# A change to a kernel

A Trainium2 kernel in raw Bass. Each change is traced through the code before it is run; then its result is given, and at the end why.

## The inputs

From the reference program:

~~~python
D_MODEL = 2048
BATCH = 1
SEQ = 256
DEPTH = 1
MLA_HEADS = 8
QK_NOPE = 128
QK_ROPE = 64
V_HEAD = 128
Q_LORA = 512
KV_LORA = 512
ROPE_THETA = 10000.0
SWA_Q_HEADS = 16
SWA_KV_HEADS = 2
SWA_GROUP = SWA_Q_HEADS // SWA_KV_HEADS
SWA_HEAD_DIM = 64
WINDOW = 128
BLOCK = 128
REL_BUCKETS = 32
REL_MAX_DIST = 128
MLP_HIDDEN = 4 * D_MODEL
EPS = 1e-6
MLA_WIDTH = MLA_HEADS * V_HEAD
SWA_WIDTH = SWA_Q_HEADS * SWA_HEAD_DIM
MIX_WIDTH = MLA_WIDTH + SWA_WIDTH
SWA_KV_WIDTH = SWA_KV_HEADS * SWA_HEAD_DIM
IN_WIDTH = Q_LORA + KV_LORA + QK_ROPE + SWA_WIDTH + 2 * SWA_KV_WIDTH
IN_SPLIT_POINTS = (
    Q_LORA,
    Q_LORA + KV_LORA,
    Q_LORA + KV_LORA + QK_ROPE,
    Q_LORA + KV_LORA + QK_ROPE + SWA_WIDTH,
    Q_LORA + KV_LORA + QK_ROPE + SWA_WIDTH + SWA_KV_WIDTH,
)
N_MEM = 256
D_MIX = D_MODEL
D_DELTA = D_MIX // 2
D_CONV = D_MIX - D_DELTA
DN_HEADS = 8
DN_HEAD_DIM = D_DELTA // DN_HEADS
DN_CONV_W = 4
DN_CHUNK = 64
CF_CONV_W = 31
XA_HEADS = 4
def setup_inputs(seed=0):
    out = dict(first_inputs(seed))
    for name, value in second_inputs(seed + 1).items():
        if name != "x":
            out[name + "_2"] = value
    return out
def setup_inputs(seed=0):
    import zlib
    import numpy as np
    out = dict(_drawn_inputs(seed))
    spreads = {}
    factors = {'q_a_norm': 6.762,
     'kv_a_norm': 4.733,
     'sinks': 5.742,
     'norm_mix_g_2': 3.559,
     'dn_norm_g_2': 8.0,
     'cf_dw_b_2': 3.141,
     'cf_ln_g_2': 19.651,
     'cf_ln_b_2': 19.602,
     'norm_xa_g_2': 8.0,
     'norm_mem_g_2': 8.0,
     'norm_mlp_g_2': 12.626,
     'norm_final_g_2': 8.004}
    for name, (base, spread) in spreads.items():
        noise = np.random.default_rng([zlib.crc32(name.encode()), seed]).standard_normal(out[name].shape)
        drawn = base * np.exp(spread * noise) if base else spread * noise
        out[name] = __import__('jax').numpy.asarray(drawn.astype(out[name].dtype))
    for name, factor in factors.items():
        out[name] = (out[name] * factor).astype(out[name].dtype)
    return out
~~~

## The kernel

This version passes the check below. Parts that the changes do not touch are left out, as marked.

~~~python
from contextlib import ExitStack
import numpy as np
import concourse.bass as bass
from concourse import mybir
P = 128
F32 = mybir.dt.float32
F32R = mybir.dt.float32r
BF16 = mybir.dt.bfloat16
I32 = mybir.dt.int32
ALU = mybir.AluOpType
ACT = mybir.ActivationFunctionType
AX = mybir.AxisListType.X
ADD, SUB, MUL, MAX, MIN = ALU.add, ALU.subtract, ALU.mult, ALU.max, ALU.min
# ... lines 14 to 16 left out
D = 2048
KT = D // P
# ... lines 19 to 23 left out
NW = 3
NR = 4
LEVELS = (1, 2, 4, 8, 16, 32, 64)
CONST_COLS = {}
def constants():
    i = np.arange(P)[:, None]
    j = np.arange(P)[None, :]
    bounds = [0] + list(range(1, 17)) + [int(np.ceil(16 * 2.0 ** (3 * t / 16))) for t in range(1, 16)] + [3e38]
# ... lines 32 to 54 left out
class Queue:
    def __init__(self, prog, name):
        self.prog, self.name, self.ops, self.seen = prog, name, [], {}
    def do(self, fn, waits=(), sig=None, inc=1):
        for w in flat(waits):
            name, value = w
            if self.seen.get(name, 0) < value:
                self.seen[name] = value
                self.ops.append((None, name, value))
        tok = None
        if sig is not None:
            assert self.prog.owner.setdefault(sig, self.name) == self.name
            self.prog.count[sig] = self.prog.count.get(sig, 0) + inc
            tok = (sig, self.prog.count[sig])
        self.ops.append((fn, sig, inc))
        return tok
def flat(ws):
# ... lines 72 to 76 left out
    for w in ws:
        yield from flat(w)
# ... lines 79 to 102 left out
class Stage:
    def __init__(self, p, name):
        self.p, self.name = p, name
    def act(self, out, in_, func, *w, **kw):
        return self.p.act.do(lambda e: e.activation(out, in_, func, **kw), w, self.name + "_a")
    def tt(self, out, a, b, op, *w):
        return self.p.dve.do(lambda e: e.tensor_tensor(out, a, b, op), w, self.name + "_v")
    def ptt(self, out, a, b, op, *w):
        return self.p.pool.do(lambda e: e.tensor_tensor(out, a, b, op), w, self.name + "_g")
    def ts(self, out, a, s1, op0, *w, s2=None, op1=None):
        if op1 is None:
            return self.p.dve.do(lambda e: e.tensor_scalar(out, a, s1, None, op0), w, self.name + "_v")
        return self.p.dve.do(lambda e: e.tensor_scalar(out, a, s1, s2, op0, op1), w, self.name + "_v")
    def stt(self, out, a, s, b, op0, op1, *w, accum_out=None):
        return self.p.dve.do(lambda e: e.scalar_tensor_tensor(out, a, s, b, op0, op1, accum_out=accum_out),
                             w, self.name + "_v")
    def red(self, out, a, op, *w):
        return self.p.dve.do(lambda e: e.tensor_reduce(out, a, AX, op), w, self.name + "_v")
    def copy(self, out, a, *w):
        return self.p.dve.do(lambda e: e.tensor_copy(out, a), w, self.name + "_v")
    def pred(self, out, mask, data, *w):
        return self.p.dve.do(lambda e: e.copy_predicated(out, mask, data), w, self.name + "_v")
    def recip(self, out, a, *w):
        return self.p.dve.do(lambda e: e.reciprocal(out, a), w, self.name + "_v")
    def vset(self, out, c, *w):
        return self.p.dve.do(lambda e: e.memset(out, c), w, self.name + "_v")
    def mm(self, out, l, r, *w, start=True, stop=True, sig=True):
        return self.p.pe.do(lambda e: e.matmul(out, l, r, start=start, stop=stop), w,
                            self.name + "_t" if sig else None)
    def tr(self, out, a, ident, *w, sig=True):
        return self.p.pe.do(lambda e: e.transpose(out, a, ident), w, self.name + "_t" if sig else None)
class Banks:
    def __init__(self, aps):
        self.aps, self.ready = aps, [(i, []) for i in range(len(aps))]
    def get(self):
        i, toks = self.ready.pop(0)
        return i, self.aps[i], toks
    def free(self, i, *toks):
        self.ready.append((i, list(toks)))
def rr(*gens):
    gens = list(gens)
    while gens:
        for g in list(gens):
            if next(g, "end") == "end":
                gens.remove(g)
        yield
# ... lines 149 to 157 stand in the diff
    at = [base]
    def place(name, shape, dt, offset=None):
        n = int(np.prod(shape[1:])) * (2 if dt == BF16 else 4)
# ... lines 161 to 165 left out
    Wt, _ = place("Wt", [P, NW, 2048], F32)
    WH, _ = place("WH", [P, NR, 1024], F32R)
    WL, _ = place("WL", [P, NR, 1024], F32R)
    XT, xt0 = place("XT", [P, 2, KT, 256], F32R)
    HT, ht0 = place("HT", [P, 2, KT, 256], F32R)
    H, h0 = place("H", [P, 2, D], F32)
    ncc = A["consts"].shape[1]
    CST, _ = place("CST", [P, ncc], F32)
    COL1, _ = place("COL1", [P, 128], F32)
    COL2, _ = place("COL2", [P, 3], F32)
    DNW, _ = place("DNW", [P, 96], F32)
    CFW, _ = place("CFW", [P, 248], F32)
    IDB, _ = place("IDB", [P, P], BF16)
    RBB, _ = place("RBB", [P, 3, 64], BF16)
    SINK, _ = place("SINK", [P, 16], F32)
    ALOG, _ = place("ALOG", [P, 16], F32)
    CS, _ = place("CS", [P, 2, 2, 32], F32)
    SM, _ = place("SM", [P, 576], F32)
    JK, _ = place("JK", [P, 512], F32)
# ... lines 185 to 191 left out
    def arena(name, shape, off, dt=F32):
        return place(name, shape, dt, ar0 + off)[0]
# ... lines 194 to 205 left out
    def dma(q, o, i, *w, sig):
        return q.do(lambda e: e.dma_start(o, i), w, sig, 16)
    plan, order = [], []
    def add_gemm(key, W, kts, chunks, segs=None):
# ... lines 210 to 213 left out
        for ci, ka, kb in segs:
# ... lines 215 to 217 left out
            c0, w = chunks[ci]
            for k0 in range(kts[0] + ka, kts[0] + kb, 4):
                plan.append((W, k0, c0, w))
# ... lines 221 to 225 left out
    bg = []
    def pump():
        for g in list(bg):
            if next(g, "end") == "end":
                bg.remove(g)
    def finish_bg():
        while bg:
            pump()
    def load(i):
        if i >= len(plan):
            return
        W, k0, c0, w = plan[i]
        src = W[k0 * P:(k0 + 4) * P, c0:c0 + w].rearrange("(t p) n -> p t n", p=P)
        dst = Wt[:, i % NW, 0:4 * w].rearrange("p (t n) -> p t n", t=4)
        if i < NW:
            for h in range(2):
                load_tok[(i, h)] = dma(p.sync, dst[:, 2 * h:2 * h + 2, :], src[:, 2 * h:2 * h + 2, :],
                                       sig=f"wfirst{i}{h}")
            return
        t = dma(p.sync, dst, src, split_tok[2 * (i - NW) + 1], sig=f"wload{i % NW}")
        load_tok[(i, 0)] = load_tok[(i, 1)] = t
    def split_to(n):
        while state["split"] <= min(n, 2 * len(plan) - 1):
# ... lines 249 to 254 left out
            a = st_w.act(hi, src, ACT.Copy, load_tok[(slot, h)], free)
# ... lines 256 to 260 left out
    def gemm(key, X, xtok, evac):
# ... lines 262 to 265 left out
        for ci, ka, kb, first, last_seg in segs:
            c0, w = chunks[ci]
# ... lines 268 to 272 left out
            for k2 in range(ka, kb, 2):
# ... lines 274 to 276 left out
                for kt in (k2, k2 + 1):
                    while xtok[kt] is None:
                        assert bg
# ... lines 280 to 294 left out
            if last_seg:
                gfree[gs] = evac(ci, c0, w, [G[gs][tb][:, 0:w] for tb in range(2)], tok)
# ... lines 297 to 305 left out
    add_gemm("w_out", A["w_out"], (0, KT), cols(0, D),
             [(0, 8, 16), (1, 8, 16), (0, 0, 8), (1, 0, 8), (2, 0, 16), (3, 0, 16)])
    def plan_mlp(tag, up, down):
        add_gemm(tag + "u0", up, (0, KT), up_chunks[0])
        for e in range(8):
            if e < 7:
                add_gemm(f"{tag}u{e + 1}", up, (0, KT), up_chunks[e + 1])
            add_gemm(f"{tag}d{e}", down, (8 * e, 8 * e + 8), cols(0, D))
# ... lines 314 to 316 left out
    add_gemm("xk", A["xa_wk_2"], (0, KT), cols(0, D))
# ... lines 318 to 394 left out
    def gen_prep():
        yield from gen_loads()
# ... lines 397 to 422 left out
    def newton(st, r, x, t, scale, *w):
        a = st.ts(x, x, scale, MUL, w, s2=EPS, op1=ADD)
        b = st.stt(t, r, -0.5, r, MUL, MUL, w)
        b = st.tt(t, t, x, MUL, a, b)
        return st.stt(r, t, 1.5, r, ADD, MUL, b)
    jk = [None]
    def rsqrt_of(st, rs, ss, lv, scale, *w):
        a = st.act(lv, ss, ACT.Ln, w, t_c, scale=scale, bias=cst("eps"))
        a = st.act(rs, lv, ACT.Exp, a, scale=-0.5)
        return newton(st, rs, ss, lv, scale, a)
    def square_sum(st, src, dst, *w):
        jk[0] = st.act(JK[:, 0:src.shape[-1]], src, ACT.Square, w, jk[0], accum_out=dst)
        return jk[0]
    class Norm:
        def __init__(self, name, src, kts, gain, dst, done, row_gain=None, squared=False):
            self.st, self.src, self.kts, self.gain, self.dst, self.done = Stage(p, name), src, kts, gain, dst, done
            self.n, self.row_gain, self.squared = kts // 4, row_gain, squared
            self.sums = [small(2 * self.n).rearrange("p (b c) -> p b c", b=2) for _ in range(1 + (row_gain is not None))]
            self.ss, self.lv, self.rs, self.r1 = (small(2) for _ in range(4))
            self.sq, self.seen, self.tok = [], 0, None
        def chunk(self, c, toks, dfree=None):
            st, src = self.st, [self.src(tb, c) for tb in range(2)]
            while not gains(self.gain):
                yield
            t_gain = gains(self.gain)
            if self.row_gain is not None:
                row, t_row = self.row_gain
                for tb in range(2):
                    a = square_sum(st, src[tb], self.sums[1][:, tb, c:c + 1], toks[tb])
                    self.sq.append(a)
                    toks[tb] = st.tt(src[tb], src[tb], row[:, c * 512:(c + 1) * 512], MUL, toks[tb], a, t_row)
            for pr in range(2):
                bi, bk, bf = banks.get()
                for q in range(2):
                    for tb in range(2):
                        o = (2 * pr + q) * P
                        t = st.tr(bk[:, q * 256 + tb * P:q * 256 + (tb + 1) * P], src[tb][:, o:o + P], ident, toks[tb],
                                  bf, t_c, sig=(q == 1 and tb == 1))
                k0 = 4 * c + 2 * pr
                for kt in (k0, k0 + 1):
                    h = st.act(self.dst(0, kt), bk[:, (kt - k0) * 256:(kt - k0 + 1) * 256], ACT.Copy, t, dfree, t_gain,
                               scale=g1(self.gain, kt))
                for kt in (k0, k0 + 1):
                    self.done[kt] = st.stt(self.dst(1, kt), bk[:, (kt - k0) * 256:(kt - k0 + 1) * 256],
                                           g1(self.gain, kt), self.dst(0, kt).bitcast(F32), MUL, SUB, h, dfree, t_gain)
                banks.free(bi, self.done[k0 + 1], h)
                if pr == 0:
                    yield
            for tb in range(2):
                self.sq.append(square_sum(st, src[tb], self.sums[0][:, tb, c:c + 1], toks[tb]))
            self.seen += 1
            if self.seen == self.n:
                yield
                self.tok = self.scale()
            yield
        def scale(self):
            st, scale = self.st, 1.0 / (self.kts * P)
            if self.row_gain is not None:
                a = st.red(self.ss, self.sums[1], ADD, self.sq)
                b = rsqrt_of(st, self.r1, self.ss, self.lv, scale, a)
                a = st.red(self.ss, self.sums[0], ADD, b)
                for _ in range(2):
                    a = st.tt(self.ss, self.ss, self.r1, MUL, a)
                a = rsqrt_of(st, self.rs, self.ss, self.lv, scale, a)
                return st.tt(self.rs, self.rs, self.r1, MUL, a)
            a = st.red(self.ss, self.sums[0], ADD, self.sq)
            a = rsqrt_of(st, self.rs, self.ss, self.lv, scale, a)
            if self.squared:
                a = st.tt(self.r1, self.rs, self.rs, MUL, a)
            return a
        def ready(self):
            while self.tok is None:
                assert bg
                pump()
            return self.tok
    def h_chunk(tb, c):
        return H[:, tb, c * 512:(c + 1) * 512]
# ... lines 500 to 503 left out
    def split2(st, hi, lo, src, *w):
        a = st.act(hi, src, ACT.Copy, *w)
# ... lines 506 to 508 left out
    turn_in = chain(*(n_in.chunk(c, [t_x[c], t_x[c]]) for c in range(4)))
# ... lines 510 to 512 left out
    bg.append(turn_in)
# ... lines 514 to 527 left out
    def gen_angles():
        st = Stage(p, "rope0")
        ang, n, nh, nl, r, c = (RT[:, i // 2, (i % 2) * 128:(i % 2) * 128 + 64].rearrange("p (b k) -> p b k", b=2)
                                for i in range(6))
        for tb in range(2):
            a = st.ts(ang[:, tb, :], cst("inv"), PF[:, tb:tb + 1], MUL, t_pf, t_c, t_c2)
        a = st.ts(n, ang, float(1.0 / TWO_PI), MUL, a, s2=MAGIC, op1=ADD)
        a = st.ts(n, n, MAGIC, SUB, a)
        a = st.ts(nh, n, 1.0 / 4096.0, MUL, a, s2=MAGIC, op1=ADD)
        a = st.ts(nh, nh, MAGIC, SUB, a, s2=4096.0, op1=MUL)
        a = st.tt(nl, n, nh, SUB, a)
        yield
        src = ang
        for cc in (C1, C2, C3):
            for part in (nh, nl):
                a = st.stt(r, part, -cc, src, MUL, ADD, a)
                src = r
        a = st.ts(r, r, 3.1415925, MIN, a, s2=-3.1415925, op1=MAX)
        b = st.ts(c, r, float(np.pi / 2), ADD, a)
        d = st.ts(ang, c, float(np.pi), ALU.is_gt, b, s2=-float(TWO_PI), op1=MUL)
        d = st.tt(c, c, ang, ADD, d)
        d = st.ts(c, c, 3.1415925, MIN, d, s2=-3.1415925, op1=MAX)
        st.act(CS[:, 1, :, :], r, ACT.Sin, a)
        t_cs[0] = st.act(CS[:, 0, :, :], c, ACT.Sin, d)
        p.act.do(lambda e: e.preload_act_table_set("natural_log_exp_and_others"))
# ... lines 553 to 559 stand in the diff
        c = st.ts(TMP[:, 0, :], PF[:, 130:258], -1.0, MUL, s2=PF[:, 1:2], op1=ADD)
        b = st.pred(ND[:, 1, :], cst("ge").bitcast(I32), TMP[:, 0, :], b, c, t_c2)
        a = st.ts(ND[:, :, :], ND[:, :, :], 0.0, MAX, a, b)
        yield
# ... lines 564 to 566 left out
        def above(k, *w):
            blk, hf = todo[k]
            nd = ND[:, blk, hf * 64:hf * 64 + 64].unsqueeze(2).to_broadcast([P, 64, 33])
            thr = cst("bounds").unsqueeze(1).to_broadcast([P, 64, 33])
            return st.tt(CC[:, :, :], nd, thr, ALU.is_ge, a, w)
        def onehot(c, free):
            return st.tt(OH[:, :, :], CC[:, :, 0:32], CC[:, :, 1:33], SUB, c, free)
        c = above(0)
# ... lines 575 to 580 stand in the diff
                bi, bk, bf = banks.get()
                bb = bk.bitcast(BF16)
                for g in range(8):
                    k0 = (g2 * 8 + g) * 4
                    t = st.tr(bb[:, g * P:(g + 1) * P], OH[:, k0:k0 + 4, :].rearrange("p k j -> p (k j)"),
                              IDB[:, :], o, bf, t_idb, sig=(g == 7))
                e = st.act(OHT[:, g2, :], bb, ACT.Copy, t, oht_free)
# ... lines 588 to 593 left out
            for g2 in range(2):
# ... lines 595 to 604 left out
                if blk == 0:
                    e = st.tt(dst, src, cst("negq")[:, k0:k0 + 32].unsqueeze(2).to_broadcast([P, 32, 16]), ADD, t)
                else:
                    e = st.act(dst, src, ACT.Copy, t)
# ... lines 609 to 615 left out
    def ev_win(ci, c0, w, acc, tok):
        st = Stage(p, "evwin")
        res = []
        ci = (ci + 2) % 5
        for tb in range(2):
            dst = PC[:, tb, c0:c0 + w] if ci < 2 else PS[:, tb, c0 - 1024:c0 - 1024 + w]
            pre = n_in.ready()
            e = (st.act(dst, acc[tb], ACT.Copy, tok, pre, scale=n_in.rs[:, 0:1]) if tb == 0
                 else st.ts(dst, acc[tb], n_in.rs[:, 1:2], MUL, tok, pre))
# ... lines 625 to 631 stand in the diff
                lambda part, kt, o=4 * ci: CT[:, part, o + kt, :], tok_c[ci])
           for ci, nm in enumerate(("q_a_norm", "kv_a_norm"))]
    Q = inht("Q", [P, 2, 1536], 0)
# ... lines 635 to 645 left out
    def rope(x1, x2, nh, *w):
        c, sn = (CS[:, i, :, :].unsqueeze(2).to_broadcast([P, 2, nh, 32]) for i in range(2))
# ... lines 648 to 651 left out
        return st2.tt(x2, t[2], t[3], ADD, a)
    def gen_swa():
        st = st3
        while (4, 1) not in tok_p or n_in.tok is None:
            yield
        hfree = [tok_x, n_in.sq]
        kr = PS[:, :, 0:64].unsqueeze(2)
# ... lines 659 to 661 left out
        for tb in range(2):
# ... lines 663 to 667 left out
        for tb in range(2):
            for g in range(2):
                src = PS[:, tb, 1088 + 64 * g:1152 + 64 * g].unsqueeze(1).to_broadcast([P, 2, 64])
# ... lines 671 to 676 left out
        t_k = st.act(KTD[:, :, :].rearrange("p g t -> p (g t)"), bk, ACT.Copy, t, hfree)
# ... lines 678 to 680 left out
        for pr in range(4):
# ... lines 682 to 687 left out
            t_q[pr] = st.act(QST[:, 2 * pr:2 * pr + 2, :].rearrange("p a t -> p (a t)"), bk, ACT.Copy, t, hfree)
# ... lines 689 to 691 left out
        for _ in rr(swa_heads(0, t_q, t_k), swa_heads(1, t_q, t_k)):
            yield
        t_swa[0] = [tok_y[13], tok_y[15]]
    def swa_heads(par, t_q, t_k):
        st = Stage(p, f"swa{par}")
        mx, ms, es, sm_, rd = (small(8) for _ in range(5))
        s_free = pt_free = t_free = None
        PTS = PTS2[par]
        spare = [t_cols, t_rbb, t_pf, t_col0, t_bias[0], [n_in.sq, tok_x]]
        if par:
            for _ in range(4):
# ... lines 703 to 705 left out
        for hg in (par, par + 2):
            g = hg // 2
            ready = []
            for i in range(4):
# ... lines 710 to 716 left out
                a = st.stt(sb[:, 0, i, :], bk[:, 0:128], 0.125, BIAS[:, h, 0, :], MUL, ADD, t, spare, s_free)
                b = st.stt(sb[:, 1, i, :], bk[:, 128:256], 0.125, BIAS[:, h, 1, :], MUL, ADD)
                c = st.stt(TMP[:, par, :], bk[:, 256:384], 0.125, BIAS[:, h, 1, :], MUL, ADD, t_free)
# ... lines 720 to 724 left out
            sk = SINK[:, 4 * hg:4 * hg + 4].unsqueeze(1).to_broadcast([P, 2, 4])
# ... lines 726 to 729 left out
            b = st.ts(mx, mx, -1.0, MUL, a)
# ... lines 731 to 734 left out
                e1.append(st.act(v[:, i, :], v[:, i, :], ACT.Exp, b, bias=mx[:, i:i + 1], accum_out=sm_[:, i:i + 1]))
                if i % 4 == 3:
                    yield
# ... lines 738 to 743 stand in the diff
                bi, bk, bf = banks.get()
                for i in range(4):
                    t = st.tr(bk[:, i * P:(i + 1) * P], sb[:, tb, i, :], ident, n, bf, sig=(i == 3))
                for i in range(2):
                    bv = bk[:, 256 * i:256 * i + 256].rearrange("p (h q) -> p h q", h=2)
                    if tb == 0:
                        ev.append(st.act(PTS[i][:, :, 0, :], bv, ACT.Copy, t, pt_free, spare))
                    else:
                        for j, mk in ((1, "gt"), (2, "le")):
                            ev.append(st.tt(PTS[i][:, :, j, :], bv, cst(mk).unsqueeze(1).to_broadcast([P, 2, P]), MUL, t,
# ... lines 754 to 782 left out
    def ev_tok(key):
        st = Stage(p, "ev" + key)
        c, isq = int(key[-1]), key[0] == "q"
        dst, norm = (Q, n_c[0]) if isq else (KV, n_c[1])
        def evac(ci, c0, w, acc, tok):
            res = []
# ... lines 789 to 791 left out
            for tb in range(2):
                d = dst[:, tb, c0:c0 + w]
                res.append(st.act(d, acc[tb], ACT.Copy, w_, scale=norm.rs[:, 0:1]) if tb == 0
                           else st.ts(d, acc[tb], norm.rs[:, 1:2], MUL, w_))
            (tok_q if isq else tok_kv)[c] = res
            if isq:
                bg.insert(0, gen_rope(c))
            return res
# ... lines 800 to 807 left out
    def gen_mla(h):
        st = Stage(p, f"mla{h % 6}")
        u = h % 6
        B = HB[u]
        mx, nm, sm_, rd = (small(2) for _ in range(4))
# ... lines 813 to 816 left out
        last = [t_swa[0], n_c[0].tok, n_c[1].tok, tok_c, hb_free[u]]
        tq, tkv = [tok_q[(192 * h) // 512], tok_q[hq]], tok_kv[h // 2]
        bi, bk, bf = banks.get()
        for tb in range(2):
            st.tr(bk[:, tb * P:(tb + 1) * P], Q[:, tb, 192 * h:192 * h + 128], ident, bf, tq, sig=False)
        for tb in range(2):
            t = st.tr(bk[0:64, 256 + tb * P:256 + (tb + 1) * P], Q[:, tb, 192 * h + 128:192 * h + 192], ident,
                      t_rope[hq], sig=(tb == 1))
        e1 = st.act(B["QN"][:, :], bk[:, 0:256], ACT.Copy, t, last)
        e3 = st.act(B["QR"][0:64, :], bk[0:64, 256:512], ACT.Copy, t, last)
        banks.free(bi, e3)
        bi, bk, bf = banks.get()
        for tb in range(2):
# ... lines 830 to 839 left out
        a = st.stt(pp[:, 0:128], bk[:, 0:128], SC, cst("negq"), MUL, ADD, t, last)
        b = st.stt(pp[:, 128:384], bk[:, 128:384], SC, CST[:, a0:a0 + 256], MUL, ADD)
# ... lines 842 to 844 left out
        c = st.ts(nm, mx, -1.0, MUL, a, b)
# ... lines 846 to 850 left out
        a = st.ts(pp[:, 0:128], pp[:, 0:128], rd[:, 0:1], MUL, c)
        b = st.ts(pp[:, 128:384], pp[:, 128:384], rd[:, 1:2], MUL, c)
# ... lines 853 to 856 left out
        e = st.act(B["PT"][:, :], bk[:, 0:384], ACT.Copy, t, last)
# ... lines 858 to 867 left out
    bg.append(chain(gen_prep(), gen_bias(), gen_swa()))
    t_win[0] = gemm("w_in", xt, tok_x, ev_win)
    for key in QKV:
        if key == "q2":
            bg.extend(gen_mla(i) for i in range(8))
# ... lines 873 to 876 left out
    t_hx = dma(p.sync, H[:, :, :], x_v, t_swa[0], sig="ld_x")
    def ev_h(name, norm=None, scaled=None):
        st = Stage(p, name)
        def evac(ci, c0, w, acc, tok):
            res = []
            for tb in range(2):
                d = H[:, tb, c0:c0 + w]
                if scaled is None:
                    res.append(st.tt(d, d, acc[tb], ADD, tok, t_hx))
                else:
                    res.append(st.stt(d, d, scaled.r1[:, tb:tb + 1], acc[tb], MUL, ADD, tok, scaled.tok))
            if norm is not None:
                bg.append(norm.chunk(ci, list(res)))
            return res
# ... lines 891 to 896 left out
    def mlp(tag, norm, X, HB_, ev_last):
# ... lines 898 to 902 left out
        st = Stage(p, f"hid{tag}")
# ... lines 904 to 906 left out
        def turn(u, e, ci, toks, free):
            b = e % 2
            for pr in range(2):
                bi, bk, bf = banks.get()
                for i in range(2):
                    for tb in range(2):
                        c = (2 * pr + i) * P
                        t = st.tr(bk[:, i * 256 + tb * P:i * 256 + (tb + 1) * P], U2[:, u, tb, c:c + P], ident, toks,
# ... lines 915 to 922 left out
        def ev_up(e):
            free = hid_free[e % 2]
            tok_hid[e % 2][:] = [None] * 8
            def evac(ci, c0, w, acc, tok):
                u = n[0] % 3
                n[0] += 1
                toks, res = [], []
                for tb in range(2):
                    r = st.act(U[:, u, tb, :], acc[tb], ACT.Relu, tok, u_free[u], norm.ready(),
                               scale=norm.r1[:, tb:tb + 1])
                    s = st.stt(U2[:, u, tb, :], acc[tb], 0.0, U[:, u, tb, :], MAX, MUL, r, u_free[u])
                    toks.append(s)
                    res.append(s)
                bg.append(turn(u, e, ci, toks, free))
                return res
# ... lines 938 to 946 left out
    MEM = arena("MEM", [P, 2, D], 40960)
    FN = arena("FN", [P, D], 0)
    m_v = A["mem_2"].rearrange("a (b p) n -> p (a b) n", p=P)
    t_fn = dma(p.sync, FN[:, :], A["final_norm"].partition_broadcast(P), t_wo, sig="ld_fn")
    t_mem = dma(p.sync, MEM[:, :, :], m_v, t_wo, sig="ld_mem")
# ... lines 952 to 956 left out
    bg.append(chain(*(n_mem.chunk(c, [t_mem, t_mem], t_hid) for c in range(4))))
# ... lines 958 to 960 left out
    AC = arena("AC", [P, 8, 256], 21504)
# ... lines 962 to 974 left out
    LNA = arena("LNA", [P, 8, 256], 8256)
    LNR = arena("LNR", [P, 256], 58368)
    KVS = arena("KVS", [P, 2, 512], 29696)
# ... lines 978 to 981 left out
    tok_k, tok_qn, tok_v = [None, None], [None, None], [None, None]
    t_zz, t_ba = [], []
    qa_free, qe_free = [None, None], [None, None]
# ... lines 985 to 991 stand in the diff
        yield
        o = GA[:, :, c * 512:(c + 1) * 512]
        g = stm.tt(o, o, QE2[:, :, :], MUL, a, t_ga[(c, 0)], t_ga[(c, 1)])
        free["ge"] = free["qe2"] = g
        yield
        for pr in range(2):
# ... lines 998 to 1004 left out
            a = stm.act(CP[:, ct:ct + 2, 30:286], bk.rearrange("p (c t) -> p c t", c=2), ACT.Copy, t, t_pad)
# ... lines 1006 to 1009 left out
    def conv31():
        cb = g_at("cf_dw_b_2")
        for c in range(8):
            t_conv[c] = stc.ts(AC[:, c, :], CP[:, c, 0:256], CFW[:, c:c + 1], MUL, t_cp, memx, t_cols,
                               s2=COL1[:, cb + c:cb + c + 1], op1=ADD)
        yield
        left, u_free, k = None, [None, None], 0
        def add(u, g, a):
            cs = slice(4 * g, 4 * g + 4)
            u_free[u] = stc.tt(AC[:, cs, :], AC[:, cs, :], PRD[u][:, :, :], ADD, a, t_conv[cs])
            t_conv[cs] = [u_free[u]] * 4
        for j in range(1, 31):
            for g in range(2):
                u = k % 2
                k += 1
                a = [stc.act(PRD[u][:, i, :], CP[:, 4 * g + i, j:j + 256], ACT.Copy, t_cp, u_free[u], t_cols,
                             scale=CFW[:, 8 * j + 4 * g + i:8 * j + 4 * g + i + 1]) for i in range(4)]
# ... lines 1027 to 1030 left out
                for _ in range(pace[0]):
                    yield
        add(*left)
        yield
    def g_at(name):
        return gcol[name]
    def qkv(kind, c, e, n):
# ... lines 1038 to 1043 stand in the diff
                for tb in range(2):
                    o = (2 * pr + i) * P
                    t = st.tr(bk[:, i * 256 + tb * P:i * 256 + (tb + 1) * P], QB[:, tb, o:o + P], ident, bf, e,
                              sig=(i == 1 and tb == 1))
            a = st.act(QC[:, 2 * pr:2 * pr + 2, 3:259], bk.rearrange("p (c t) -> p c t", c=2), ACT.Copy, t,
# ... lines 1049 to 1053 left out
        for j in range(4):
            for i in range(4):
                w = DNW[:, j * 24 + "qkv".index(kind) * 8 + 4 * c + i:][:, 0:1]
                if j == 0:
                    tk[i] = st.act(A_[:, i, :], QC[:, i, 0:256], ACT.Copy, a, qa_free[u], free["ge"], t_cols, scale=w)
                else:
                    tk[i] = st.stt(A_[:, i, :], QC[:, i, j:j + 256], w, A_[:, i, :], MUL, ADD, tk[i])
            yield
        free["qc"] = tk[3]
        qa, qe = (t[:, :, :].rearrange("p c t -> p (c t)") for t in (A_, E_))
        a = yield from sigm_steps(st, qe, qa, tk, qe_free[v], free["qe2"], memx)
        yield
# ... lines 1066 to 1071 stand in the diff
                    t = st.tr(bk[:, i * P:(i + 1) * P], A_[:, i, tb * P:(tb + 1) * P], ident, bf, a, sig=(i == 3))
                w = st.act(VT[:, tb, 4 * c:4 * c + 4, :].rearrange("p h d -> p (h d)"), bk, ACT.Copy, t, memx, qe_free)
                banks.free(bi, w)
            tok_v[c] = w
# ... lines 1076 to 1088 left out
        d = st.act(qe, qe, ACT.Exp, d, scale=-0.5)
        yield
        dst = (KTn if kind == "k" else QTn)[:, 4 * c:4 * c + 4, :].rearrange("p c t -> p (c t)")
        r = st.stt(dst, qa, 1.0 if kind == "k" else float(128.0 ** -0.5), qe, MUL, MUL, d, memx)
# ... lines 1093 to 1099 left out
    def ev_mix(ci, c0, w, acc, tok):
        res = []
# ... lines 1102 to 1104 left out
        def put(tb, o, x, *w):
            return (stm.act(o, x, ACT.Copy, w, scale=n_mix.rs[:, 0:1]) if tb == 0
                    else stm.ts(o, x, n_mix.rs[:, 1:2], MUL, w))
        for tb in range(2):
# ... lines 1109 to 1115 left out
            else:
                z0 = c0 - 3072
# ... lines 1118 to 1123 left out
            res.append(r)
        t_mx[ci] = res
        if ci == 2:
            bg.append(gate(2, 0))
# ... lines 1128 to 1134 stand in the diff
            bg.append(qkv(*qkv_at[ci], res, ci - 4))
        return res
    def memx_all():
        n_mem.ready()
        return memx, n_mem.tok
    def start_conv():
        t = stm.vset(QC[:, :, 0:3], 0.0, free["qc"])
        t_pad2[0] = t
        bg.append(chain(conv31(), gen_ln()))
        yield
    kx, vx = (nc.dram_tensor(n, [2 * P, D], F32).ap().rearrange("(b p) n -> p b n", p=P) for n in ("kx", "vx"))
    def gates():
        st = Stage(p, "gates")
        v = [small(16).rearrange("p (b h) -> p b h", b=2) for _ in range(5)]
        be, x, nx, gv, gl = v
        a = st.ts(be, BA[:, :, 0:8], LOW, MAX, t_ba)
        dt = ALOG[:, 8:16].unsqueeze(1).to_broadcast([P, 2, 8])
        b = st.tt(x, BA[:, :, 8:16], dt, ADD, t_late)
        b = st.ts(nx, x, -1.0, MUL, b)
        b = st.tt(nx, nx, x, MAX, b)
        yield
        a = st.act(be, be, ACT.Exp, a, scale=-1.0)
        b = st.act(nx, nx, ACT.Exp, b, scale=-1.0)
# ... lines 1158 to 1160 left out
        a = st.ts(be, be, 1.0, ADD, a)
        t_be = st.recip(be, be, a)
        a = st.stt(x, x, 0.0, nx, MAX, ADD, b)
        t_g = st.stt(gv, x, -1.0, gl[:, 0:1, :].to_broadcast([P, 2, 8]), MUL, MUL, a, c)
# ... lines 1165 to 1168 left out
        gc, eg, nbeg = (small(16).rearrange("p (b h) -> p b h", b=2) for _ in range(3))
# ... lines 1170 to 1174 left out
        n = st.stt(nbeg, be, -1.0, eg, MUL, MUL, e, t_be)
        GT.update(be=be, gv=gv, gc=gc, eg=eg, nbeg=nbeg)
        t_gt.extend([a, e, n])
        yield
    def gen_ln():
        st = Stage(p, "cln")
        fl = lambda t: t[:, :, :].rearrange("p c t -> p (c t)")
        bi, bk, bf = banks.get()
        for c in range(8):
            t = st.mm(bk[:, 0:256], cst("mean"), AC[:, c, :], t_conv[c], bf, start=(c == 0), stop=(c == 7))
        a = st.tt(AC[:, :, :], AC[:, :, :], bk[:, 0:256].unsqueeze(1).to_broadcast([P, 8, 256]), SUB, t)
        banks.free(bi, a)
        yield
        b = st.act(fl(LNA), fl(AC), ACT.Square, a)
        yield
        bi, bk, bf = banks.get()
        for c in range(8):
            t = st.mm(bk[:, 0:256], cst("mean"), LNA[:, c, :], b, bf, start=(c == 0), stop=(c == 7))
        a = st.ts(LNA[:, 0, :], bk[:, 0:256], 1.0, MUL, t, s2=EPS, op1=ADD)
        banks.free(bi, a)
        yield
        b = st.act(LNR[:, :], LNA[:, 0, :], ACT.Ln, a)
        b = st.act(LNR[:, :], LNR[:, :], ACT.Exp, b, scale=-0.5)
# ... lines 1198 to 1211 stand in the diff
            ev.append(e)
        yield
# ... lines 1214 to 1219 stand in the diff
        for c in range(2):
            hl.append(st.act(HT[:, 0, 8 + 4 * c:12 + 4 * c, :], LNA[:, 4 * c:4 * c + 4, :], ACT.Copy, ev[c], t_xs))
        yield
        for c in range(2):
            a = st.tt(HT[:, 1, 8 + 4 * c:12 + 4 * c, :], LNA[:, 4 * c:4 * c + 4, :],
# ... lines 1225 to 1229 left out
    def gen_delta():
        st = Stage(p, "delta")
        be, gv, gc, eg, nbeg = (GT[n] for n in ("be", "gv", "gc", "eg", "nbeg"))
# ... lines 1233 to 1235 left out
        prev = [t_mixg, t_gt, tok_k, tok_qn, tok_v, qa_free, qe_free]
        def h3(bk):
            return bk.rearrange("p (h c) -> p h c", h=4)
        def bc(v, n=8):
            return v.unsqueeze(2).to_broadcast([P, n, P])
        def mk(name, n=8):
            return cst(name).unsqueeze(1).to_broadcast([P, n, P])
        def decay(b, *w):
            return st.tt(M[:, :, :], bc(gv[:, b, :]), mk("le"), MUL, w)
        a = decay(0, prev)
        for b in range(2):
# ... lines 1247 to 1249 left out
            for hb in range(2):
                bi, bk, bf = banks.get()
                t = st.mm(bk, cst("ones"), M[:, 4 * hb:4 * hb + 4, :].rearrange("p h c -> p (h c)"), a, bf)
                ev.append(st.tt(DT[:, 4 * hb:4 * hb + 4, :], h3(bk), bc(gc[:, b, 4 * hb:4 * hb + 4], 4), SUB, t, prev))
# ... lines 1254 to 1256 left out
            c = st.tt(DT[:, :, :], DT[:, :, :], mk("negt"), ADD, ev)
# ... lines 1258 to 1261 left out
            for hb in range(2):
                bi, bk, bf = banks.get()
                t = st.mm(bk, cst("ones"), M[:, 4 * hb:4 * hb + 4, :].rearrange("p h c -> p (h c)"), a, bf)
                ev.append(st.tt(AT[:, 4 * hb:4 * hb + 4, :], h3(bk), DT[:, 4 * hb:4 * hb + 4, :], MUL, t, t_dt, prev))
# ... lines 1266 to 1271 stand in the diff
                for i in range(4):
                    k = KTn[:, 4 * hb + i, lo:hi]
                    t = st.mm(bk[:, i * P:(i + 1) * P], k, k, tok_k, bf, sig=(i == 3))
# ... lines 1275 to 1285 left out
                t_kb.append(st.act(KB[b][:, hs, :].rearrange("p h c -> p (h c)"), bk, ACT.Copy, t, prev))
# ... lines 1287 to 1292 left out
            p_free = [prev, o_red[0]]
            bts = [BT, DT]
            t_bt = st.tt(BT[:, :, :], AT[:, :, :], mk("lev1"), MUL, t_at, prev)
            if b == 0:
                t_kd = st.tt(KB[0][:, :, :], KB[0][:, :, :], DT[:, :, P - 1:P].to_broadcast([P, 8, P]), MUL, t_kb, t_dt)
            bt_free = [prev, [t_qk, t_dt] + ([t_kd] if b == 0 else [])]
            yield
            for li, lev in enumerate(LEVELS):
                bt = bts[li % 2]
                t_p = []
                for hb in range(2):
                    hs = slice(4 * hb, 4 * hb + 4)
# ... lines 1305 to 1312 left out
                    t_p.append(st.act(PP[:, hs, :].rearrange("p h c -> p (h c)"), bk, ACT.Copy, t, p_free))
                    banks.free(bi, t_p[-1])
                bt_free[li % 2] = t
                if lev == 1:
                    t_mt = [st.tt(MT[:, hs, :], mk("ident", 4), bt[:, hs, :], SUB, t_bt, prev)
                            for hs in (slice(0, 4), slice(4, 8))]
# ... lines 1319 to 1323 left out
                if lev == 1:
                    for hb in range(2):
                        hs = slice(4 * hb, 4 * hb + 4)
# ... lines 1327 to 1331 left out
                for hb in range(2):
                    hs = slice(4 * hb, 4 * hb + 4)
# ... lines 1334 to 1353 left out
            if b == 1:
                for hb in range(2):
# ... lines 1356 to 1360 left out
                    for i in range(4):
                        h = 4 * hb + i
                        r = st.stt(VT[:, b, h, :], bk[:, i * P:(i + 1) * P], nbeg[:, b, h:h + 1], VT[:, b, h, :],
                                   MUL, ADD, t, t_vb)
# ... lines 1365 to 1367 left out
            for hb in range(2):
                hs = slice(4 * hb, 4 * hb + 4)
# ... lines 1370 to 1374 left out
                t_u[hb] = st.act(U[:, hs, :].rearrange("p h c -> p (h c)"), bk, ACT.Copy, t, u_free)
# ... lines 1376 to 1380 left out
            for hb in range(2):
                hs = slice(4 * hb, 4 * hb + 4)
# ... lines 1383 to 1386 left out
                t_o_[hb] = st.act(VT[:, b, hs, :].rearrange("p h c -> p (h c)"), bk, ACT.Copy, t)
# ... lines 1388 to 1395 left out
                if b == 0:
                    s1_tok[hb] = st.act(QTn[:, hs, 0:P], h3(bk), ACT.Copy, t)
# ... lines 1398 to 1401 left out
            if b == 1:
                yield
                for hb, bi, bk, ts in t_s:
                    for i in range(4):
                        h = 4 * hb + i
                        r = st.stt(VT[:, b, h, :], bk[:, i * P:(i + 1) * P], eg[:, b, h:h + 1], VT[:, b, h, :],
                                   MUL, ADD, ts, t_o_[hb])
                    t_o_[hb] = r
                    banks.free(bi, r)
            prev = [t, t_o_]
            bg.append(gen_o(b, list(t_o_), p_free))
    o_red, t_xs = [None, None], [None, None]
    def gen_o(b, toks, p_free):
        st = Stage(p, f"out{b}")
        ss, lv, rs = small(8), small(8), small(8)
        sq = E0
        yield
        a = st.act(sq[:, :, :], VT[:, b, :, :], ACT.Square, toks, p_free)
        yield
        o_red[b] = a = st.red(ss, sq[:, :, :], ADD, a)
        yield
        a = st.act(lv, ss, ACT.Ln, a, scale=1.0 / P, bias=cst("eps"))
# ... lines 1424 to 1430 stand in the diff
            hs = slice(4 * i, 4 * i + 4)
            v = VT[:, b, hs, :].rearrange("p h c -> p (h c)")
            a = st.tt(v, v, Z[i][:, b, :], MUL, a, t_zs[(i, b)])
# ... lines 1434 to 1437 left out
        st = Stage(p, "turn_o")
        for pr in range(4):
# ... lines 1440 to 1445 left out
            h = st.act(hi_, bk, ACT.Copy, t, t_xs, scale=COL2[:, 2:3])
            a = st.stt(lo_, bk, COL2[:, 2:3], hi_.bitcast(F32), MUL, SUB, h, t_xs)
# ... lines 1448 to 1452 left out
    def sigm_steps(st, o, x, *w):
        t = st.act(o, x, ACT.Abs, *w)
        t = st.act(o, o, ACT.Exp, t, scale=-1.0)
        t = st.act(o, o, ACT.Ln, t, bias=cst("ones")[:, 0:1])
        yield
        t = st.stt(o, x, 0.0, o, MIN, SUB, t)
        yield
# ... lines 1460 to 1471 stand in the diff
        pump()
    st_kv = Stage(p, "evkvx")
    t_st = [None]
    def ev_spill(dst, name, toks):
        def evac(ci, c0, w, acc, tok):
            res = [st_kv.act(KVS[:, 0, :], acc[0], ACT.Copy, tok, t_st[0], free["qe"], scale=n_mem.rs[:, 0:1]),
                   st_kv.ts(KVS[:, 1, :], acc[1], n_mem.rs[:, 1:2], MUL, tok, t_st[0], free["qe"])]
            t_st[0] = dma(p.sync, dst[:, :, c0:c0 + w], KVS[:, :, :], res, sig=name)
            toks[ci] = t_st[0]
            return res
        return evac
    bg.insert(0, gen_delta())
    bg.append(gen_z())
# ... lines 1485 to 1487 left out
    XV = arena("XV", [P, 2, D], 0)
    XKT = arena("XKT", [P, KT, 256], 16384)
    XKB = arena("XKB", [P, 2, D], 32768)
# ... lines 1491 to 1493 left out
    def gen_xk():
        while None in tok_m:
            yield
        t_lk.append(dma(p.sync, XKB[:, :, :], kx, list(t_kx.values()), tok_m, sig="ld_kx"))
        t_lv.append(dma(p.sync, XV[:, :, :], vx, list(t_vx.values()), tok_m, sig="ld_vx"))
        for _ in range(8):
            yield
        for pr in range(8):
# ... lines 1502 to 1508 left out
            t_xk[pr] = (stx.act(o, bk, ACT.Copy, t, tok_m) if pr % 2 else stx.copy(o, bk, t, tok_m))
# ... lines 1510 to 1513 left out
    bg.append(gen_xk())
    n_xa = next_norm("lnxa", "norm_xa_g_2", xt)
    t_wo2 = gemm("w_out_2", ht, tok_m, ev_h("evwo2", n_xa, n_mix))
    QX = arena("QX", [P, 2, 2, 512], 32768)
# ... lines 1518 to 1524 left out
    def head(h, e):
        st = stx
# ... lines 1527 to 1529 left out
        for pr in range(2):
# ... lines 1531 to 1536 left out
            tq.append(st.act(QXT[:, u, 2 * pr:2 * pr + 2, :].rearrange("p c t -> p (c t)"), bk, ACT.Copy, t, x_free[u],
# ... lines 1538 to 1542 left out
        for tb in range(2):
# ... lines 1544 to 1548 left out
        a = st.ts(mx, mx, -XSC, MUL, a)
        yield
        r = [st.act(v[:, tb, :], bk[:, tb * 256:(tb + 1) * 256], ACT.Exp, a, x_free[u], t_xk, scale=XSC,
# ... lines 1552 to 1555 left out
        a = [st.ts(v[:, tb, :], v[:, tb, :], rd[:, tb:tb + 1], MUL, a) for tb in range(2)]
# ... lines 1557 to 1562 left out
        e = st.act(PXT[:, u, :, :].rearrange("p m t -> p (m t)"), bk, ACT.Copy, t, x_free[u], t_xk)
# ... lines 1564 to 1578 left out
    def ev_xq(ci, c0, w, acc, tok):
# ... lines 1580 to 1582 left out
        res = [stx.act(QX[:, u, 0, :], acc[0], ACT.Copy, tok, qx_free[u], scale=n_xa.rs[:, 0:1]),
               stx.ts(QX[:, u, 1, :], acc[1], n_xa.rs[:, 1:2], MUL, tok, qx_free[u])]
        bg.append(head(ci, res))
        return res
    gemm("xq", xt, n_xa.done, ev_xq)
    n_m2 = next_norm("lnm2", "norm_mlp_g_2", xt, squared=True)
# ... lines 1589 to 1594 stand in the diff
        def __init__(self):
            self.sums, self.sq = small(8).rearrange("p (b c) -> p b c", b=2), []
            self.toks = [[None] * 4, [None] * 4]
        def __call__(self, ci, c0, w, acc, tok):
            res = []
# ... lines 1600 to 1611 stand in the diff
    finish_bg()
# ... lines 1613 to 1626 stand in the diff
NAMES = ["x", "positions", "rel_bias", "attn_norm", "w_in", "q_a_norm", "w_q_b", "kv_a_norm", "w_kv_b", "sinks",
         "w_out", "mlp_norm", "w_up", "w_down", "final_norm", "mem_2", "norm_mix_g_2", "w_in_2", "dn_conv_w_2",
         "dn_a_log_2", "dn_dt_bias_2", "dn_norm_g_2", "cf_dw_w_2", "cf_dw_b_2", "cf_ln_g_2", "cf_ln_b_2", "w_out_2",
         "norm_xa_g_2", "norm_mem_g_2", "xa_wq_2", "xa_wk_2", "xa_wv_2", "xa_wo_2", "norm_mlp_g_2", "mlp_w1_2",
         "mlp_w2_2", "norm_final_g_2"]
LAYERED = {"x", "rel_bias", "final_norm", "mem_2", "norm_final_g_2"}
def kernel(**inputs):
    import concourse.bacc as bacc
    from concourse.bass_utils import run_bass_kernel_spmd
# ... lines 1636 to 1645 left out
    out = nc.dram_tensor("out_0", (1, 256, D), F32, kind="ExternalOutput").ap()
# ... lines 1647 to 1649 left out
~~~

## The check

Each version is built for the chip and then run in the instruction-level simulator with its race detector on. The run must end, and the outputs must be finite and agree with the reference within bounds. A version can fail by a data race, a semaphore race, a deadlock, NaN or inf, wrong values, a read of memory that it has not written, or a refusal by the build. The simulator fills memory that was never written with NaN and refuses most reads of bytes that still belong to an earlier tile.

## Change 1, to the kernel above

~~~diff
--- before.py
+++ after.py
@@ -149,9 +149,8 @@
 def chain(*gens):
     for g in gens:
         yield from g
-def drain(g):
-    for _ in g:
-        pass
+def one_step():
+    yield
 def build(nc, A, out):
     p = Prog(nc)
     base = -(-nc.sbuf_base // 64) * 64
@@ -553,7 +552,6 @@
         yield
     t_cs = [None]
     def gen_bias():
-        yield from gen_angles()
         st = stb
         a = st.ts(ND[:, 0, :], PF[:, 2:130], -1.0, MUL, t_pf, s2=PF[:, 0:1], op1=ADD)
         b = st.ts(ND[:, 1, :], PF[:, 2:130], -1.0, MUL, s2=PF[:, 1:2], op1=ADD)
@@ -575,6 +573,7 @@
         yield
         o = onehot(c, None)
         yield
+        yield from gen_angles()
         for k, (blk, hf) in enumerate(todo):
             ev = []
             for g2 in range(2):
@@ -625,7 +624,7 @@
             res.append(e)
             tok_p[(ci, tb)] = e
         if ci in (0, 1):
-            bg.insert(0, n_c[ci].chunk(0, list(res)))
+            bg.insert(0, chain(one_step(), n_c[ci].chunk(0, list(res))))
         return res
     tok_c = [[None] * 4, [None] * 4]
     n_c = [Norm(f"ln_c{ci}", lambda tb, c, o=512 * ci: PC[:, tb, o:o + 512], 4, nm,
@@ -738,6 +737,7 @@
             d = st.tt(sm_, sm_, es, ADD, e1, e2)
             d = st.recip(rd, sm_, d)
             n = st.tt(v, v, rd.unsqueeze(2).to_broadcast([P, 8, P]), MUL, d)
+            yield
             yield
             ev = []
             for tb in range(2):
@@ -985,7 +985,7 @@
     tok_z = [[t_zz, qa_free], [t_zz, qa_free]]
     t_ga, t_cp = {}, [None] * 8
     free = {"ge": None, "qe2": None, "qb": None, "qc": None, "qa": qa_free, "qe": qe_free}
-    pace = [3]
+    pace = [2]
     def gate(ci, c):
         e = t_mx[ci]
         a = yield from sigm_steps(stm, QE2[:, :, :], GE[:, :, :], e, free["qe2"])
@@ -1038,6 +1038,7 @@
         st = stq
         u, v = (0, 1, 0, 1, 0, 1)[n], (0, 1, 0, 1, 0, 0)[n]
         A_, E_ = QA[u], QE[v]
+        yield
         for pr in range(2):
             bi, bk, bf = banks.get()
             for i in range(2):
@@ -1066,6 +1067,7 @@
         a = st.tt(qa, qa, qe, MUL, a)
         yield
         if kind == "v":
+            yield
             for tb in range(2):
                 bi, bk, bf = banks.get()
                 for i in range(4):
@@ -1128,7 +1130,7 @@
         if ci == 3:
             bg.append(chain(gate(3, 1), start_conv()))
         if ci == 9:
-            pace[0] = 0
+            pace[0] = 1
         if ci == 10:
             bg.append(gates())
         if ci in qkv_at:
@@ -1198,14 +1200,18 @@
         yield
         a = st.stt(LNA[:, 1, :], LNR[:, :], -0.5, LNR[:, :], MUL, MUL, b)
         a = st.tt(LNA[:, 1, :], LNA[:, 1, :], LNA[:, 0, :], MUL, a)
-        a = st.stt(LNR[:, :], LNA[:, 1, :], 1.5, LNR[:, :], ADD, MUL, a)
-        a = st.tt(LNA[:, :, :], AC[:, :, :], LNR[:, :].unsqueeze(1).to_broadcast([P, 8, 256]), MUL, a, t)
-        yield
-        b = []
+        r = st.stt(LNR[:, :], LNA[:, 1, :], 1.5, LNR[:, :], ADD, MUL, a)
+        yield
+        m, b = [], []
+        for g4 in range(2):
+            cs = slice(4 * g4, 4 * g4 + 4)
+            m.append(st.tt(LNA[:, cs, :], AC[:, cs, :], LNR[:, :].unsqueeze(1).to_broadcast([P, 4, 256]), MUL, r, t))
+            yield
         for c in range(8):
             g, bb = (COL1[:, gcol[n] + c:gcol[n] + c + 1] for n in ("cf_ln_g_2", "cf_ln_b_2"))
-            b.append(st.ts(AC[:, c, :], LNA[:, c, :], g, MUL, a, s2=bb, op1=ADD))
-        yield
+            b.append(st.ts(AC[:, c, :], LNA[:, c, :], g, MUL, m, s2=bb, op1=ADD))
+            if c % 4 == 3:
+                yield
         ev = []
         for c in range(2):
             e = yield from sigm_steps(st, LNA[:, 4 * c:4 * c + 4, :], AC[:, 4 * c:4 * c + 4, :], b)
@@ -1214,6 +1220,7 @@
         for c in range(2):
             cs = slice(4 * c, 4 * c + 4)
             ev[c] = st.tt(LNA[:, cs, :], AC[:, cs, :], LNA[:, cs, :], MUL, ev[c])
+            yield
         while t_xs[1] is None:
             yield
         hl = []
@@ -1266,6 +1273,7 @@
                 banks.free(bi, ev[-1])
             yield
             t_at, t_qk, t_kb = [], [], []
+            pace[0] = 0
             for hb in range(2):
                 hs = slice(4 * hb, 4 * hb + 4)
                 bi, bk, bf = banks.get()
@@ -1424,7 +1432,9 @@
         r = st.act(rs, lv, ACT.Exp, a, scale=-0.5)
         yield
         a = newton(st, rs, ss, lv, 1.0 / P, r)
+        yield
         a = st.tt(VT[:, b, :, :], VT[:, b, :, :], rs.unsqueeze(2).to_broadcast([P, 8, P]), MUL, a)
+        yield
         for i in range(2):
             while t_zs[(i, b)] is None:
                 yield
@@ -1460,12 +1470,14 @@
         return st.act(o, o, ACT.Exp, t)
     def gen_z():
         st = Stage(p, "silu_z")
-        prev = None
+        for _ in range(8):
+            yield
         for b in range(2):
             for i in range(2):
                 a = yield from sigm_steps(st, ZT[:, i, :], Z[i][:, b, :], tok_z[i], t_zs[(i, 0)] if b else None)
                 yield
                 t_zs[(i, b)] = st.tt(Z[i][:, b, :], Z[i][:, b, :], ZT[:, i, :], MUL, a)
+                yield
     o_tok = [None, None]
     t_mixg = gemm("mix", ht, mix_x, ev_mix)
     while not t_gt or None in tok_v:
@@ -1589,6 +1601,7 @@
     t_xo = gemm("xo", ht, tok_yx, ev_h("evxo", n_m2))
     FG = arena("FG", [P, D], 0)
     t_fg = dma(p.sync, FG[:, :], A["norm_final_g_2"].partition_broadcast(P), t_xo, sig="ld_fg")
+    FO = arena("FO", [P, 2, D], 40960)
     o_v = out.rearrange("a (b p) n -> p (a b) n", p=P)
     st_l = Stage(p, "last")
     class Last:
@@ -1600,12 +1613,11 @@
             for tb in range(2):
                 d = H[:, tb, c0:c0 + w]
                 r = st_l.tt(d, d, acc[tb], ADD, tok)
-                a = square_sum(st_l, d, self.sums[:, tb, ci:ci + 1], r)
-                self.sq.append(a)
+                self.sq.append(square_sum(st_l, d, self.sums[:, tb, ci:ci + 1], r))
                 res.append(r)
             for tb in range(2):
-                d = H[:, tb, c0:c0 + w]
-                self.toks[tb][ci] = st_l.tt(d, d, FG[:, c0:c0 + w], MUL, self.sq, t_fg)
+                self.toks[tb][ci] = st_l.tt(FO[:, tb, c0:c0 + w], H[:, tb, c0:c0 + w], FG[:, c0:c0 + w], MUL, res,
+                                            t_xo, t_fg)
             return res
     fin = Last()
     mlp("m2", n_m2, xt, HT, fin)
@@ -1613,14 +1625,19 @@
     ss, lv, rs = small(2), small(2), small(2)
     a = st_l.red(ss, fin.sums, ADD, fin.sq)
     a = rsqrt_of(st_l, rs, ss, lv, 1.0 / D, a)
+    t_out = {}
     for c in range(4):
         for tb in range(2):
-            d = H[:, tb, c * 512:(c + 1) * 512]
+            d = FO[:, tb, c * 512:(c + 1) * 512]
             t = fin.toks[tb][c]
-            e = (st_l.act(d, d, ACT.Copy, a, t, scale=rs[:, 0:1]) if tb == 0 and c < 2
+            on_act = tb == 0 and c < 2
+            e = (st_l.act(d, d, ACT.Copy, a, t, scale=rs[:, 0:1]) if on_act
                  else st_l.ts(d, d, rs[:, tb:tb + 1], MUL, a, t))
-            t_out = dma(p.sync, o_v[:, tb, c * 512:(c + 1) * 512], d, e, sig="st_out")
-    p.sync.do(lambda e: e.nop(), [t_out])
+            if tb == 0 and c >= 2:
+                t_out["act"] = dma(p.act, o_v[:, tb, c * 512:(c + 1) * 512], d, e, sig="st_outa")
+            else:
+                t_out["sp"] = dma(p.sync, o_v[:, tb, c * 512:(c + 1) * 512], d, e, sig="st_out")
+    p.sync.do(lambda e: e.nop(), list(t_out.values()))
     assert state["half"] == 2 * len(plan)
     with ExitStack() as ctx:
         p.run(ctx)
~~~

### Trace

1. The hunks in order.
 - `drain` goes, `one_step` comes.
 - `gen_angles` moves behind the first `onehot`: RT, CS, DVE and ACT order.
 - `n_c` chunks start one pump later: PC, CT.
 - `swa_heads`: one more yield.
 - `pace`: 2, then 1 at `ci == 9`, then 0 inside `gen_delta`.
 - `qkv`: a first yield, and one for kind "v": QB, QC, QA, QE, VT.
 - `gen_ln`: the LNA multiply split into two halves; more yields.
 - `gen_o`: two yields. `gen_z`: eight leading yields, one per turn, `prev` dropped.
 - End: new arena FO at 40960, `[P, 2, D]`. `Last` writes FO. Two output DMAs go to the ACT queue with new semaphore `st_outa`; the final wait takes two tokens.

2. `drain` and `prev`: no printed line calls `drain`, and the whole printed body of `gen_z` never reads `prev`. Omitted lines could call `drain`; nothing printed suggests it.

3. Does moving `gen_angles` remove a DVE wait? It waited for `t_pf, t_c, t_c2`. The first ND write now waits for `t_pf` itself and `pred` waits for `t_c2`. `above` reads `cst("bounds")` with only `a`, and `a` follows `pred`, so `t_c2` is covered. If bounds came with `t_c`, the path runs through `turn_in`, which is in `bg` ahead of the chain: its transposes wait for `t_c`, its ACT copies wait for those, and its DVE `stt` waits for the copies. DVE has then waited past `t_c` before the bias compare, given that `gen_prep` runs first.

4. Can RT overlay CC, OH or ND, so that late angles destroy a live one-hot? RT's placement is left out. In the old order Sin on ACT read `r` and `c` in RT, while ND, CC and OH were written by DVE with no printed wait on Sin. An overlay of those slots would already have lacked a direct wait there, though waits of other work on the same queues may have covered it. For the remaining RT slots no overlay is shown.
 CS: `gen_swa` follows `gen_bias` in one chain, so `t_cs[0]` is set before it. `gen_rope` is created only by a q evacuation, after the five chunks of w_in. The extra delay is a few pumps. No yield stands between Sin and `preload_act_table_set`, so no foreign activation enters there.

5. `one_step`: q's GEMM pumps while `xtok[kt] is None`, and `norm.ready()` pumps too, so a one-step delay cannot leave a missing token.
 The swa yield stands after `n` and before `banks.get()`. `ev`, `n` and `sb` belong to one generator. `t_swa[0]` comes at most a couple of pumps later per head; the lines just before `t_hx` are left out, so how they wait for it cannot be read.

6. `qkv` delay: does QB get overwritten before its transposes are issued? The next writer is the evacuation one chunk later, after 16 k-tiles in pairs. The pump lines are partly hidden, but eight pairs against about three steps leaves room. QC: `free["qc"]` is set after four `j` steps, and the next `qkv` shifts by the same first yield. For n=4 and n=5, both on `QE[0]`, the first yield shifts both alike. The "v" yield comes after the product `qa*qe`, whose reads of QE precede it. `tok_v` is awaited by `while not t_gt or None in tok_v`.

7. `pace`: conv31 may outlive the mix GEMM and overlap `gen_delta`. Example: 60 (j, g) trips, three pumps each until ci 9, then two each; a remainder can still be open when `gen_delta` enters. There `pace[0] = 0` makes the rest issue faster, one trip per pump.
 Is the delta's memory shared with PRD or CP? `prev` holds QA and QE tokens but no `t_conv`, and PRD's `u_free` is local to conv31, so no delta write ever waited for it. A shared buffer would have lacked a wait before as well. The old `gen_ln` already lived beside the delta, since it waits for `t_xs[1]`, which comes from the output turn; so LNA, which it reads after that wait, had to be apart from delta memory. AC spans 21504–29696 and LNA 8256–16448; KVS begins at 29696. The addresses of CP and PRD are left out. This stays the least visible point.

8. `gen_ln` split. `r` reads `LNA[:, 1]`; both products wait for `r` and for `t`, the last mean matmul that read LNA. The first half overwrites `LNA[:, 0]` and `LNA[:, 1]` only after `r`. The in-place affine into AC waits for the list `m`, so both halves' AC reads are finished. `sigm_steps` writes LNA with waits on `b`, all eight affine reads. `hl` uses the updated `ev[c]`.

9. `gen_z` late: `gen_o` loops on `while t_zs[(i, b)] is None: yield`, so a late product is waited for. ZT's placement is left out; its own second trip waits for `t_zs[(i, 0)]`. `gen_xk` loads XKB and XV only after every `tok_m` exists, which needs both `gen_o` and `gen_ln`.

10. FO: 2*2048*4 = 16384 bytes, 40960 to 57344, the range of MEM. MEM was loaded with only `t_wo`, so its load and the first MLP could overlap; the MLP's U and U2 must therefore lie elsewhere, and the same `mlp` now runs beside FO. Earlier tenants (part of XKB, 32768–49152, and attention scratch) are closed by `t_xo`: the xo GEMM consumes `tok_yx` from the heads. The FO write waits for `res, t_xo, t_fg`; H is now only read by the square sum and by this multiply, so dropping the `self.sq` wait leaves two reads. The statistic still uses unscaled H, and FO = H·FG is later scaled by `rs`: the same value.

11. Output DMAs: ACT takes (c=2, tb=0) and (c=3, tb=0), so `st_outa` ends at 32; sync takes six, so `st_out` ends at 96. Each has one issuing queue, which the `owner` assert requires. The Trainium skill's DMA page says only the full increment of 16 means landed, and that DMAs in flight on one semaphore make intermediate values misleading; only the full totals are awaited, by the nop on both last tokens. The same page lists ACT as an HWDGE issuer, and this is a plain fp32 copy. The DVE result `e` is waited for before each DMA.

12. Deadlock: tokens are tuples made before they are waited for, so reordering generators cannot form a cycle; the new yields do not hold a bank in the printed lines. Only one semaphore is added.

13. Weighing: the riskiest accesses are FO (closed by `res, t_xo, t_fg` and MEM's former place) and conv31 beside the delta (no printed overlap). No printed line yields a fault. The forecast is a pass, with the hidden addresses and hidden pump counts as the remaining doubt.

Verdict before the run: it passes the check (chance of passing: 77 in 100).

### Result

The version passed the check. It also gave the right result on a Trainium2 chip.

## Why change 1 passed

A near version failed with a semaphore race:

~~~text
SemaphoreRace: SP (I-1133) waits for semaphore $252 st_out >= 16, which can be met by SP (I-1117) (incremented it to 16) and also by SP (I-1127) (incremented it to 96): on hardware the wait may pass after either.
~~~

From that version to this one:

~~~diff
--- before.py
+++ after.py
@@ -1626,5 +1626,5 @@
     a = st_l.red(ss, fin.sums, ADD, fin.sq)
     a = rsqrt_of(st_l, rs, ss, lv, 1.0 / D, a)
-    t_out = []
+    t_out = {}
     for c in range(4):
         for tb in range(2):
@@ -1635,8 +1635,8 @@
                  else st_l.ts(d, d, rs[:, tb:tb + 1], MUL, a, t))
             if tb == 0 and c >= 2:
-                t_out.append(dma(p.act, o_v[:, tb, c * 512:(c + 1) * 512], d, e, sig="st_outa"))
+                t_out["act"] = dma(p.act, o_v[:, tb, c * 512:(c + 1) * 512], d, e, sig="st_outa")
             else:
-                t_out.append(dma(p.sync, o_v[:, tb, c * 512:(c + 1) * 512], d, e, sig="st_out"))
-    p.sync.do(lambda e: e.nop(), [t_out])
+                t_out["sp"] = dma(p.sync, o_v[:, tb, c * 512:(c + 1) * 512], d, e, sig="st_out")
+    p.sync.do(lambda e: e.nop(), list(t_out.values()))
     assert state["half"] == 2 * len(plan)
     with ExitStack() as ctx:
~~~

The fragile place is the end of the program. Six output DMAs on `p.sync` share `st_out`, reaching 96; two on `p.act` share `st_outa`, reaching 32. `do` emits a wait for each token whose value exceeds the one already seen.

The near version appended all eight tokens to `t_out` and passed `[t_out]` to the nop. The first token is `st_out` 16, so SP waited for `st_out >= 16` with later DMAs already issued on the same semaphore. The message names that wait and says both I-1117 (to 16) and I-1127 (to 96) can meet it. The Trainium skill's DMA page gives the rule: a semaphore counts engine completions, and with two DMAs in flight an intermediate value can be filled by the later one.

Here each trip overwrites `t_out["sp"]` or `t_out["act"]`, so `list(t_out.values())` holds only 96 and 32. Each total needs every increment of its semaphore, so the printed lines leave no partial value to mistake. The near version's list also contained the final totals, so its early wait was likely harmless on a chip (not run). The version here passed the simulator and, separately, gave the right result on a chip.

The trace in hindsight. The forecast was right. Step 11 decided it: six times 16 is 96, two times 16 is 32, and only those totals are awaited. Step 13 ranked FO and conv31 above this place, although the near version broke exactly here.

Step 8 is false in "The in-place affine into AC": it reads `LNA[:, c, :]` and writes `AC[:, c, :]`; its conclusion stands.

Step 11 is false in "The DVE result `e` is waited for before each DMA": for `tb == 0 and c < 2` the value `e` comes from `st_l.act`, so two of the six sync DMAs wait for an ACT result. That each DMA waits for its own `e` stands.

Step 7's `t_xs[1]`, "which comes from the output turn", has no printed support: the printed turn takes `t_xs` as a wait, and the line that sets it is left out. Step 7's "A shared buffer would have lacked a wait before as well" does not follow from the printed lines: `prev` holds `t_mixg`, and tokens of later work on the same queues may have covered the part of the convolution already issued. Steps 4, 6, 7 and 9 rested partly on unprinted placements or pump counts. The pass shows no fault from them in the runs made.

To carry over. When output DMAs are spread over queues, check that the final wait takes only the last total of each shared semaphore, because an intermediate total can be met by a later DMA still in flight, unless that DMA is ordered after the increments that the total counts.
